# A change to a kernel

A Trainium2 kernel in raw Bass. Each change is traced through the code before it is run; then its result is given, and at the end why.

## The inputs

From the reference program:

~~~python
D_MODEL = 1024
BATCH = 1
SEQ = 1024
DEPTH = 2
DEC_BATCH = 8
DEC_SEQ = 16
PAST_LEN = 512
CHUNK = 64
Q_BLOCK = 128
N_A = DEPTH // 2
N_B = DEPTH - N_A
M_HEADS = 4
M_DK = D_MODEL // (2 * M_HEADS)
M_DV = D_MODEL // M_HEADS
M_QK = M_HEADS * M_DK
M_V = M_HEADS * M_DV
M_PROJ = 2 * M_QK + M_V + D_MODEL + 2 * M_HEADS
DA_HEADS = 8
DA_DH = D_MODEL // (2 * DA_HEADS)
DA_Q = DA_HEADS * 2 * DA_DH
FFN_HIDDEN = -(-8 * D_MODEL // (3 * 256)) * 256
N_BUCKETS = 32
MAX_DISTANCE = 128
EPS = 1e-6
kernel_name = 'yoco_mlstm_diffattn_stream_step'
_drawn_inputs = setup_inputs
def setup_inputs(seed: int = 0) -> dict:
    key = jax.random.key(seed)
    ks = jax.random.split(key, 32)
    nrm = lambda k, shape, s=1.0: jax.random.normal(k, shape, jnp.float32) * s
    D = D_MODEL
    b_gate = jnp.concatenate([nrm(ks[10], (N_A, M_HEADS), 0.1),
                              3.0 + 3.0 * jax.random.uniform(ks[11], (N_A, M_HEADS), jnp.float32)], axis=-1)
    return {
        'x_prompt': nrm(ks[0], (BATCH, SEQ, D)),
        'x_sample': nrm(ks[1], (DEC_BATCH, DEC_SEQ, D)),
        'state_C': nrm(ks[2], (N_A, DEC_BATCH, M_HEADS, M_DV, M_DK), 0.5),
        'state_n': nrm(ks[3], (N_A, DEC_BATCH, M_HEADS, M_DK)),
        'state_m': nrm(ks[4], (N_A, DEC_BATCH, M_HEADS)),
        'cache_k': nrm(ks[5], (DEC_BATCH, PAST_LEN, DA_HEADS, 2, DA_DH)),
        'cache_v': nrm(ks[6], (DEC_BATCH, PAST_LEN, DA_HEADS, 2 * DA_DH)),
        'norm_g': 1.0 + nrm(ks[7], (DEPTH, 4, D), 0.02),
        'mlstm_w_in': nrm(ks[8], (N_A, D, M_PROJ), D ** -0.5),
        'mlstm_b_gate': b_gate,
        'mlstm_g_head': 1.0 + nrm(ks[12], (N_A, M_HEADS, M_DV), 0.02),
        'mlstm_w_out': nrm(ks[13], (N_A, M_V, D), M_V ** -0.5),
        'kv_g': 1.0 + nrm(ks[14], (D,), 0.02),
        'kv_w': nrm(ks[15], (D, 2 * DA_Q), D ** -0.5),
        'rel_bias': nrm(ks[16], (N_BUCKETS, DA_HEADS), 0.5),
        'diff_w_q': nrm(ks[17], (N_B, D, DA_Q), D ** -0.5),
        'diff_lam_q1': nrm(ks[18], (N_B, DA_DH), 0.1),
        'diff_lam_k1': nrm(ks[19], (N_B, DA_DH), 0.1),
        'diff_lam_q2': nrm(ks[20], (N_B, DA_DH), 0.1),
        'diff_lam_k2': nrm(ks[21], (N_B, DA_DH), 0.1),
        'diff_g_head': 1.0 + nrm(ks[22], (N_B, 2 * DA_DH), 0.02),
        'diff_w_o': nrm(ks[23], (N_B, DA_Q, D), DA_Q ** -0.5),
        'ffn_w_in': nrm(ks[24], (DEPTH, D, 2 * FFN_HIDDEN), D ** -0.5),
        'ffn_w_out': nrm(ks[25], (DEPTH, FFN_HIDDEN, D), FFN_HIDDEN ** -0.5),
    }
def setup_inputs(seed=0):
    import zlib
    import numpy as np
    out = dict(_drawn_inputs(seed))
    spreads = {}
    factors = {'kv_g': 2.873, 'diff_g_head': 6.0}
    for name, (base, spread) in spreads.items():
        noise = np.random.default_rng([zlib.crc32(name.encode()), seed]).standard_normal(out[name].shape)
        drawn = base * np.exp(spread * noise) if base else spread * noise
        out[name] = __import__('jax').numpy.asarray(drawn.astype(out[name].dtype))
    for name, factor in factors.items():
        out[name] = (out[name] * factor).astype(out[name].dtype)
    return out
~~~

## The kernel

This version passes the check below. Parts that the changes do not touch are left out, as marked.

~~~python
from contextlib import ExitStack
import math
import numpy as np
import concourse.bass as bass
from concourse import mybir
F32 = mybir.dt.float32
F32R = mybir.dt.float32r
ALU = mybir.AluOpType
ACT = mybir.ActivationFunctionType
AX_X = mybir.AxisListType.X
P = 128
D = 1024
SEQ = 1024
NB = 8
SL = 16
PAST = 512
T = SEQ + NB * SL
NT = T // P
KT = D // P
TC = 384
NC = T // TC
TQ = T // 4
# ... lines 23 to 26 left out
FF = 2816
FG = FF // 256
NBUCK = 32
# ... lines 30 to 35 left out
C_ID, C_ONE, C_MP, C_MS = 0, 128, 256, 384
# ... lines 37 to 69 left out
def bucket_onehot():
    rel = np.arange(TBL) - (NEAR - 1)
    half = NBUCK // 2
# ... lines 73 to 78 left out
UNITS = {"gates": 1, "q_m": 4, "k_m": 4, "v_m": 8, "o_m": 8, "out_m": 8, "ffn0": 6 * FG,
         "q_a": 8, "k_a": 8, "v_a": 8, "out_a": 8, "ffn1": 6 * FG}
GROUPS = {"norm_in": 1, "gates": 1, "q_m": 4, "k_m": 4, "v_m": 8, "o_m": 8, "out_m": 8,
          "post0": 1, "ffn0": 12 * FG, "post1": 1, "q_a": 8, "k_a": 8, "v_a": 8,
          "out_a": 8, "post2": 1, "ffn1": 12 * FG, "post3": 1}
def starts(sizes):
    at, out = 0, {}
    for name, n in sizes.items():
        out[name] = at
        at += n
    out["end"] = at
    return out
U0 = starts(UNITS)
G0 = starts(GROUPS)
SPLITS = ["in", "out_m", "ffn0", "q_a", "kv_a", "out_a", "ffn1"]
# ... lines 94 to 103 stand in the diff
          y_prompt, y_sample, p_C, p_n, p_m, p_k, p_v, s_C, s_n, s_m, s_k, s_v):
    ctx = ExitStack()
    with ctx, nc.allow_non_contiguous_dma(reason="a few gates, stabilisers and tables of rows"):
        def sem(name):
            return ctx.enter_context(nc.semaphore(name))
        base = -(-nc.sbuf_base // 32) * 32
        FB = KT * T * 4
        def at(name, off, shape, dt=F32):
# ... lines 112 to 121 left out
        F0 = at("F0", base, [P, KT, T])
        F1 = at("F1", base + FB, [P, KT, T])
        XB = base + 2 * FB
        XHI = at("XHI", XB, [P, KT, T], F32R)
        XLO = at("XLO", XB + FB, [P, KT, T], F32R)
        keep = Region(base + 4 * FB, nc.sbuf_usable_end)
        WRAW = [keep(f"WRAW{s}", [P, 8, P]) for s in range(2)]
        WHI = [keep(f"WHI{s}", [P, 8, P], F32R) for s in range(2)]
        WLO = [keep(f"WLO{s}", [P, 8, P], F32R) for s in range(2)]
        CST = keep("CST", [P, C_N])
        GROW = keep("GROW", [81, P])
        GALL = keep("GALL", [P, 81])
        GN = GALL[:, 0:64].rearrange("p (l n k) -> p l n k", l=2, n=4)
# ... lines 135 to 137 left out
        EPSC = keep("EPSC", [P, 1])
        ZERO = keep("ZERO", [P, 8])
        BG = keep("BG", [36, 1])
        RS = keep("RS", [P, T])
        HALF = keep("HALF", [P, DH])
        VT = RS
        RT = keep("RT", [P, NT])
        W = (keep.at, nc.sbuf_usable_end)
        r = Region(*W)
        ACC = r("ACC", [P, T])
        SQ = [r(f"SQ{i}", [P, T]) for i in range(2)]
# ... lines 149 to 151 left out
        ACCX = r("ACCX", [P, T])
        SQX = [r(f"SQX{i}", [P, T]) for i in range(2)]
# ... lines 154 to 157 left out
        HHI = r("HHI", [P, 2, T], F32R)
        HLO = r("HLO", [P, 2, T], F32R)
# ... lines 160 to 176 left out
        COL = r("COL", [P, P])
# ... lines 178 to 193 left out
        QM = r("QM", [P, NB, P])
# ... lines 195 to 244 left out
        PS = ctx.enter_context(nc.psum_tensor("PS", [P, 8, 512], F32))
        def G(o):
            s = o % 2
            return PS[:, 3 * s:3 * s + 3, 0:TC]
# ... lines 249 to 252 left out
        ones = CST[:, C_ONE:C_ONE + P]
# ... lines 254 to 274 left out
        w_split = sem("w_split")
        unit_free = sem("unit_free")
        group_ready = sem("group_ready")
        group_free = [sem(f"group_free{s}") for s in range(2)]
        x_hi = sem("x_hi")
        x_split = sem("x_split")
# ... lines 281 to 287 left out
        sq_ready = sem("sq_ready")
        sq_used = sem("sq_used")
        acc_ready = sem("acc_ready")
        rt_ready = sem("rt_ready")
        rs_ready = sem("rs_ready")
        res_mul = sem("res_mul")
        pre_sum = sem("pre_sum")
        pre_rt = sem("pre_rt")
# ... lines 296 to 302 stand in the diff
        gate_act = sem("gate_act")
        nt_tr = sem("nt_tr")
# ... lines 305 to 309 left out
        hh_ready = sem("hh_ready")
        h_ready = sem("h_ready")
        def bc(ap, n):
            return bass.AP(ap.tensor, ap.offset, [list(x) for x in ap.ap] + [[0, n]])
# ... lines 314 to 321 stand in the diff
        B_KN, B_R, B_S, B_NUM, B_SMALL = 6, 2, 3, 4, 7
        X_N, X_COL, X_CTN = 64, 128, 256
# ... lines 324 to 368 left out
        CI, CA, CM, CW = 0, 32, 64, 96
# ... lines 370 to 761 left out
        def low_plain(dve, low, which):
            src, n = (F0, 1) if which == "m" else (F1, 5)
# ... lines 764 to 832 left out
            return P1[n % 2] if j else P0[n % 3]
        def table_sp(sp):
# ... lines 835 to 841 stand in the diff
                for h in range(4):
                    for j in range(2):
                        p0 = 32 * h + SL * j
                        sp.dma_start(BS[p0:p0 + SL, hg, :], bass.AP(TB.tensor, (4 * hg + h) * TBL + P - SL, [[1, SL], [1, 144]])
                                     ).then_inc(at_const, 16)
            for n, v in enumerate((lam_q1, lam_k1, lam_q2, lam_k2)):
                sp.dma_start(LQ[:, n, :], bass.AP(v.tensor, v.offset, [[0, P], [1, 64]])).then_inc(at_const, 16)
        def attention_sp(sp):
            sp.wait_ge(nsv_sent, VSTORED)
# ... lines 851 to 905 left out
        def attention_pe(pe):
# ... lines 907 to 929 left out
            def out_half(c):
                i, half = c // 2, c % 2
# ... lines 932 to 998 left out
            def s_scores(m):
# ... lines 1000 to 1004 left out
                for h in range(4):
                    r0 = 32 * h
                    pe.matmul(PS[r0:r0 + 32, 4, :], QZ[:, b, 4 * hg + h, :], KTS[:, h, :], start=True, stop=True,
                              tile_position=(0, r0))
# ... lines 1009 to 1264 left out
        def store_y_pe(pe):
            def turn(n):
# ... lines 1267 to 1276 left out
                dst = y_pair(kind, i)
# ... lines 1278 to 1326 left out
        def _(sp):
# ... lines 1328 to 1339 left out
            def load(par, u, src):
                sp.wait_ge(w_split, u + 1)
                dst = WRAW[par][:, :, :]
                if src.shape[1] == 2:
                    dst = dst.rearrange("p (k m) c -> p k (m c)", k=2)
# ... lines 1345 to 1349 left out
            def columns(name, view, col0=0):
                u0 = U0[name]
# ... lines 1352 to 1354 left out
            def ffn(name):
                layer, u0 = FFN_L[name], U0[name]
                fi = f_in[:, layer]
                fo = f_out[:, layer]
                par = [(u0 + 1 + n) % 2 for n in range(2)]
                load(u0 % 2, u0, fi[:, :, 0:P])
                def group(g, last):
                    u = u0 + 1 + 6 * g
                    load(par[0], u, fi[:, :, bass.ds(FF + 256 * g, P)])
                    load(par[1], u + 1, fi[:, :, bass.ds(P + 256 * g, P)])
                    load(par[0], u + 2, fi[:, :, bass.ds(FF + P + 256 * g, P)])
                    k = 3
                    if not last:
                        load(par[1], u + 3, fi[:, :, bass.ds(256 + 256 * g, P)])
                        k = 4
                    for j in range(2):
                        src = fo[:, bass.ds(g, 1), :, j * 512:(j + 1) * 512]
                        load(par[(k + j) % 2], u + k + j, src.rearrange("p a k m -> p (a k) m"))
                with sp.Fori(0, FG - 1) as g:
                    group(g, False)
                group(FG - 1, True)
# ... lines 1376 to 1394 left out
        def _(pool):
# ... lines 1396 to 1404 left out
            def split(par, u, landed):
# ... lines 1406 to 1411 left out
            def pair(first, i):
                for j in range(2):
                    par = (first + j) % 2
# ... lines 1415 to 1440 left out
            single(U0["ffn1"] + 1)
            pool.wait_ge(f1_dead, 2)
            pool.memset(F1[:, :, :], 0.0).then_inc(f1_zero, 1)
            run(U0["ffn1"] + 2, 64)
# ... lines 1445 to 1454 stand in the diff
                if signals is None:
                    signals = first
                for c in range(NC):
                    mm = pe.matmul(out[:, c, :], wh, rhs_hi[:, chunk(c)], start=first, stop=False)
                    if signals and c == 0:
                        mm.then_inc(unit_free, 1)
                for c in range(NC):
                    pe.matmul(out[:, c, :], wh, rhs_lo[:, chunk(c)], start=False, stop=False)
                for c in range(NC):
                    mm = pe.matmul(out[:, c, :], wl, rhs_hi[:, chunk(c)], start=False, stop=last)
                return mm
            def unit_in(u, upar, o0, ostep, i, split=None, between=None):
                pe.wait_ge(w_split, u + 3)
# ... lines 1468 to 1508 stand in the diff
                for j in range(2):
                    mm = pe.matmul(PS[:, 6 + j, 0:TQ], ones[32 * j:32 * j + 1, :], RQ[32 * j:32 * j + 1, :], start=True, stop=True)
                mm.then_inc(pre_bc, 1)
            def spread_last(norm):
                n = PRES.index(norm)
                pe.wait_ge(pre_cp, 2 * n + 1)
# ... lines 1515 to 1521 stand in the diff
                    for j in range(first, 2):
# ... lines 1523 to 1530 stand in the diff
                    pe.wait_ge(group_free[par], o // 2 + 2 + i)
                    pe.wait_ge(nt_cp, 2 * (first + n) + 1 + 2 * 2 * i)
# ... lines 1533 to 1535 left out
                def turn_last(n, i):
                    pe.wait_ge(nt_cp, 2 * (first + n) + 2 + 2 * 2 * i)
                    pe.transpose(PS[:, 6, 0:P], vt[:, tile(NT - 1)], ident).then_inc(nt_tr, 1)
                def unit(j, i, turns, split=None):
# ... lines 1540 to 1545 left out
                    unit_in(u0 + j + 2 * i, (u0 + j) % 2, o, 2, i, split, between).then_inc(group_ready, 1)
                unit(0, 0, False, split)
                unit(1, 0, True)
                with pe.Fori(1, UNITS[name] // 2) as i:
                    unit(0, i, True)
                    unit(1, i, True)
# ... lines 1552 to 1573 stand in the diff
                    for k in range(first, n):
                        unit_in(u + k, par[k % 2], o0 + 1 + k, 12, g).then_inc(group_ready, 1)
                    for j in range(2):
                        upar = par[(n + j) % 2]
                        pe.wait_ge(w_split, u + n + j + 3)
                        order = [(m, k) for m in range(4) for k in range(2)]
                        if last and j == 0:
# ... lines 1581 to 1591 stand in the diff
                with pe.Fori(1, FG - 1) as g:
                    group(g, False)
                group(FG - 1, True)
# ... lines 1595 to 1613 left out
            for t in range(NT):
                mm = pe.matmul(G(G0["norm_in"])[:, t // 3, (t % 3) * P:(t % 3 + 1) * P], bc(RT[:, t], P), ident, start=True, stop=True)
                if t == 0:
                    mm.then_inc(unit_free, 1)
            mm.then_inc(group_ready, 1)
            first_two(0, G0["gates"], 0)
            linear("q_m", begun=1)
            linear("k_m")
# ... lines 1622 to 1671 stand in the diff
                act.activation(RQ[:, :], PS[:, 7, 0:TQ], ACT.Ln, bias=EPSC[:, 0:1], scale=1.0 / D)
                act.drain()
# ... lines 1674 to 1692 stand in the diff
            def evacuate(name, dst, fn=ACT.Copy, scale=1.0):
                o0, n = G0[name], GROUPS[name]
                with act.Fori(0, n // 2) as i:
                    for j in range(2):
                        act.wait_ge(group_ready, o0 + j + 1 + 2 * i)
                        out = dst[:, bass.ds(j + 2 * i, 1), :].rearrange("p a (c t) -> p (a c) t", c=NC)
                        act.activation(out, G(o0 + j), fn, scale=scale).then_inc(group_free[(o0 + j) % 2], 1)
# ... lines 1700 to 1717 left out
            def ffn(name):
                l = FFN_L[name]
                def gate(n):
                    act.wait_ge(sg_raw, n)
                    act.activation(SG[:, :, :], SG[:, :, :], ACT.Silu)
                    act.drain().then_inc(sg_ready, 1)
                def hidden(t, n):
                    act.wait_ge(hf_ready, n + 1)
                    act.activation(HHI[:, t, :].rearrange("p (c t) -> p c t", c=NC), HF[:, :, :], ACT.Copy).then_inc(hh_ready, 1)
                h0 = 2 * FG * l
                gate(1 + h0)
                def group(g, last):
                    hidden(0, h0 + 1 + 2 * g)
                    gate(h0 + 2 + 2 * g)
                    hidden(1, h0 + 2 + 2 * g)
                    if not last:
                        gate(h0 + 3 + 2 * g)
                with act.Fori(0, FG - 1) as g:
                    group(g, False)
                group(FG - 1, True)
            def load_x(i):
                src = xp[:, i, :] if i < NT - 1 else xs
# ... lines 1740 to 1753 left out
            act.dma_start(XS, F0[:, :, :]).then_inc(x_saved, 16)
            act.wait_ge(w_split, 2)
            act.activation(RT[:, :], RT[:, :], ACT.Ln, bias=EPSC[:, 0:1], scale=1.0 / D)
            act.drain()
            act.activation(RT[:, :], RT[:, :], ACT.Exp, scale=-0.5).then_inc(rt_ready, 1)
            act.wait_ge(group_ready, G0["norm_in"] + 1)
            act.activation(RS[:, :].rearrange("p (c t) -> p c t", c=NC), G(G0["norm_in"]), ACT.Copy
                           ).then_inc(group_free[G0["norm_in"] % 2], 1)
            act.drain().then_inc(rs_ready, 1)
# ... lines 1763 to 1769 stand in the diff
            act.activation(BR[:, :], LF[:, :], ACT.Abs)
            act.drain()
            act.activation(BR[:, :], BR[:, :], ACT.Exp, scale=-1.0)
            act.drain()
            act.activation(BR[:, :], BR[:, :], ACT.Ln, bias=CST[0:MH, C_ONE:C_ONE + 1]).then_inc(gate_act, 1)
# ... lines 1775 to 1777 left out
            act.activation(ROWS[0:MH, :], LF[:, :], ACT.Exp).then_inc(gate_act, 1)
            act.wait_ge(gate_dve, 3)
            act.activation(ROWS[64:64 + MH, :], BR[:, :], ACT.Exp, scale=-1.0)
            act.activation(ROWS[96:96 + MH, :], LF[:, :], ACT.Exp).then_inc(gate_act, 1)
            act.dma_start(p_m.rearrange("a b h -> h (a b)"), BR[:, SEQ - 1:SEQ]).then_inc(m_out, 16)
            act.dma_start(s_m.rearrange("a b h -> h (a b)"), BR[:, SEQ + SL - 1::SL]).then_inc(m_out, 16)
            evacuate("k_m", F1[:, 4:8, :], scale=DK ** -0.5)
            values("v_m", NSV, vsc[:, 0:NT - 1, :], vsc[:, NT - 1, :], 0)
            act.wait_ge(x_saved, 16)
            evacuate("o_m", F0, ACT.Sigmoid)
# ... lines 1788 to 1819 stand in the diff
        def _(dve):
            def add_squares(name, k, acc, sq):
                if k == 0 or k == KT - 1:
                    return
                dve.wait_ge(sq_ready, squares_ready(name, k))
                dve.drain()
                if k == 1:
                    dve.tensor_tensor(acc[:, :], sq[0][:, :], sq[1][:, :], ALU.add).then_inc(sq_used, 2)
                else:
# ... lines 1829 to 1838 stand in the diff
                    dve.drain()
                    dve.scalar_tensor_tensor(XN[k % 2][:, :], F0[:, k, :], gain(k), RS[:, :], ALU.mult,
                                             ALU.mult).then_inc(xn_ready, 1)
                    if k:
# ... lines 1843 to 1860 stand in the diff
                    for j in range(2):
                        dve.wait_ge(group_ready, o0 + j + 1 + 2 * i)
                        out = F1[:, bass.ds(j + 2 * i, 1), :].rearrange("p a (c t) -> p (a c) t", c=NC)
                        dve.scalar_tensor_tensor(out, G(o0 + j), 0.125, RS[:, :].rearrange("p (c t) -> p c t", c=NC), ALU.mult,
                                                 ALU.mult).then_inc(group_free[(o0 + j) % 2], 1)
# ... lines 1866 to 1877 left out
            def ffn(name):
# ... lines 1879 to 1897 left out
                def group(g, last):
# ... lines 1899 to 1902 left out
                    if not last:
                        gate(o0 + 4, g, 12)
                    n = 3 if last else 4
# ... lines 1906 to 1914 stand in the diff
                            add_squares(POSTS[1 + 2 * l], m - 1, ACCX, SQX)
                gate(o0, 0, 0)
                scaled_gate(h0 + 1)
                with dve.Fori(0, FG - 1) as g:
# ... lines 1919 to 1970 left out
            for sample in (False, True):
                n = SL if sample else P
                v = by_chunk(RR, sample)
                dve.tensor_tensor(by_chunk(LF, sample), by_chunk(IG, sample), bc(v[:, :, n - 1], n), ALU.subtract)
            dve.drain().then_inc(gate_dve, 1)
            mlstm_dve(dve)
            low_plain(dve, low, "m")
# ... lines 1978 to 1990 stand in the diff
                low_gain(4, k, lambda k: GKV[:, k:k + 1])
            dve.wait_ge(x_saved, 32)
            evacuate_values("k_a", UNITS["v_m"], F0)
            evacuate_values("v_a", UNITS["v_m"] + UNITS["k_a"])
            attention_dve(dve)
            low_plain(dve, low, "a")
# ... lines 1997 to 2004 stand in the diff
            store_y_dve(dve)
_INS = ['x_prompt', 'x_sample', 'state_C', 'state_n', 'state_m', 'cache_k', 'cache_v', 'norm_g', 'mlstm_w_in',
# ... lines 2007 to 2027 left out
~~~

## The check

Each version is built for the chip and then run in the instruction-level simulator with its race detector on. The run must end, and the outputs must be finite and agree with the reference within bounds. A version can fail by a data race, a semaphore race, a deadlock, NaN or inf, wrong values, a read of memory that it has not written, or a refusal by the build. The simulator fills memory that was never written with NaN and refuses most reads of bytes that still belong to an earlier tile.

## Change 1, to the kernel above

~~~diff
--- before.py
+++ after.py
@@ -94,10 +94,16 @@
 POSTS = ["post0", "post1", "post2", "post3"]
 PRES = ["pre0", "pre1", "pre2"]
 NORMS = ["norm_in", "post0", "pre0", "post1", "pre1", "post2", "pre2", "post3"]
-def squares_ready(name, k):
-    return KT * (NORMS.index(name) - 1) + k + 1
-def squares_used(name, k):
-    return (KT - 1) * (NORMS.index(name) - 1) + k + 1
+NCK = NC * KT
+SQ_AT = starts({n: NCK if n in PRES else KT if n == "post3" else KT - 1 + NC for n in POSTS[:1] + [
+    m for p in zip(PRES, POSTS[1:]) for m in p]})
+USED_AT = starts({n: NCK - 1 if n in PRES else KT - 1 for n in list(SQ_AT)[:-1]})
+X_AT = starts({n: NCK if n in ("ffn0", "q_a", "ffn1") else KT for n in SPLITS})
+RS_AT = starts({n: 2 if n in POSTS else 1 for n in NORMS})
+def squares_ready(name, n):
+    return SQ_AT[name] + n + 1
+def squares_used(name, n):
+    return USED_AT[name] + n + 1
 def build(nc, x_prompt, x_sample, state_C, state_n, state_m, cache_k, cache_v, norm_g, mlstm_w_in,
           mlstm_b_gate, mlstm_g_head, mlstm_w_out, kv_g, kv_w, rel_bias, diff_w_q, lam_q1, lam_k1,
           lam_q2, lam_k2, diff_g_head, diff_w_o, ffn_w_in, ffn_w_out, consts, resets, onehot,
@@ -296,7 +302,10 @@
         pre_bc = sem("pre_bc")
         pre_cp = sem("pre_cp")
         sg_raw = sem("sg_raw")
-        res_ready = [sem("res_even"), sem("res_odd")]
+        res_ready = sem("res_ready")
+        last_part = sem("last_part")
+        post_part = sem("post_part")
+        f1_part = sem("f1_part")
         f1_dead = sem("f1_dead")
         f1_zero = sem("f1_zero")
         gate_dve = sem("gate_dve")
@@ -314,8 +323,10 @@
         def rep(ap, n):
             a = [list(x) for x in ap.ap]
             return bass.AP(ap.tensor, ap.offset, [a[0], [0, n]] + a[1:])
-        def updated(eng, n, k):
-            eng.wait_ge(res_ready[k % 2], n * KT // 2 + k // 2 + 1)
+        def updated(eng, name, step):
+            eng.wait_ge(res_ready, NCK * PRES.index(name) + step + 1)
+        def chunk(c):
+            return slice(c * TC, (c + 1) * TC)
         FFN_L = {"ffn0": 0, "ffn1": 1}
         def tile(i):
             return slice(i * P, (i + 1) * P)
@@ -835,7 +846,7 @@
             sp.wait_ge(tb_cp, 1)
             sp.dma_start(TB, TBS[:, :]).then_inc(tb_out, 16)
         def tables_sp(sp):
-            sp.wait_ge(x_split, 5 * KT)
+            sp.wait_ge(x_split, X_AT["out_a"])
             sp.wait_ge(tb_out, 16)
             sp.dma_start(RAWB[:, :, :], bass.AP(TB.tensor, 0, [[1, P], [TBL, DH], [1, NEAR]])).then_inc(at_const, 16)
             for hg in range(2):
@@ -1445,10 +1456,18 @@
             store_y_pool(pool)
         @blocks.tensor
         def _(pe):
-            def chunk(c):
-                return slice(c * TC, (c + 1) * TC)
             def free_wait(o0, step, i):
                 pe.wait_ge(group_free[o0 % 2], o0 // 2 + 1 + (step // 2) * i)
+            def three_late(out, par, kt, m, rhs_hi, rhs_lo, low_ready):
+                wh = WHI[par][:, kt, m:m + P]
+                wl = WLO[par][:, kt, m:m + P]
+                for w in (wh, wl):
+                    for c in range(NC):
+                        pe.matmul(out[:, c, :], w, rhs_hi[:, chunk(c)], start=False, stop=False)
+                pe.wait_ge(h_ready, low_ready)
+                for c in range(NC):
+                    mm = pe.matmul(out[:, c, :], wh, rhs_lo[:, chunk(c)], start=False, stop=True)
+                return mm
             def three(out, par, kt, m, rhs_hi, rhs_lo, first, last, signals=None):
                 wh = WHI[par][:, kt, m:m + P]
                 wl = WLO[par][:, kt, m:m + P]
@@ -1468,41 +1487,71 @@
                 free_wait(o0, ostep, i)
                 for k in range(KT):
                     if split is not None:
-                        pe.wait_ge(x_split, KT * split + k + 1)
+                        pe.wait_ge(x_split, X_AT[SPLITS[split]] + k + 1)
                     if between is not None:
                         between(k)
                     mm = three(G(o0), upar, k, 0, XHI[:, k, :], XLO[:, k, :], k == 0, k == KT - 1)
                 return mm
-            def first_two(u, o, split, norm=None):
+            def first_two(u, o, split):
                 pe.wait_ge(w_split, u + 4)
                 free_wait(o, 0, 0)
                 free_wait(o + 1, 0, 0)
                 lag = 3
                 for step in range(KT + lag):
-                    if norm is not None and step == KT + lag - 1:
-                        spread_root(norm)
                     for j, k in ((0, step), (1, step - lag)):
                         if not 0 <= k < KT:
                             continue
                         if j == 0:
-                            pe.wait_ge(x_split, KT * split + k + 1)
+                            pe.wait_ge(x_split, X_AT[SPLITS[split]] + k + 1)
                         mm = three(G(o + j), (u + j) % 2, k, 0, XHI[:, k, :], XLO[:, k, :], k == 0, k == KT - 1,
                                    j == 1 and step == KT)
                         if k == KT - 1:
                             mm.then_inc(group_ready, 1)
-                    if norm is not None and step < KT:
+            def three_part(out, par, kt, m, rhs_hi, rhs_lo, c, first, last, signals=False):
+                wh = WHI[par][:, kt, m:m + P]
+                wl = WLO[par][:, kt, m:m + P]
+                mm = pe.matmul(out[:, c, :], wh, rhs_hi[:, chunk(c)], start=first, stop=False)
+                if signals:
+                    mm.then_inc(unit_free, 1)
+                pe.matmul(out[:, c, :], wh, rhs_lo[:, chunk(c)], start=False, stop=False)
+                return pe.matmul(out[:, c, :], wl, rhs_hi[:, chunk(c)], start=False, stop=last)
+            def first_two_parts(u, o, split, norm, post):
+                pe.wait_ge(w_split, u + 4)
+                free_wait(o, 0, 0)
+                lag = 2
+                for step in range(NCK + lag):
+                    for j, n in ((0, step), (1, step - lag)):
+                        if not 0 <= n < NCK:
+                            continue
+                        c, k = divmod(n, KT)
+                        if j == 0:
+                            pe.wait_ge(x_split, X_AT[SPLITS[split]] + n + 1)
+                        elif n == 0:
+                            pe.wait_ge(rs_ready, RS_AT[post] + 1)
+                        elif n == KT:
+                            free_wait(o + 1, 0, 0)
+                        mm = three_part(G(o + j), (u + j) % 2, k, 0, XHI[:, k, :], XLO[:, k, :], c, k == 0, k == KT - 1,
+                                        j == 1 and step == NCK)
+                        if n == NCK - 1:
+                            mm.then_inc(group_ready, 1)
+                    if 1 <= step < NCK:
+                        token_sums(norm, step - 1)
+                    if step == NCK - 1:
                         token_sums(norm, step)
-                if norm is not None:
-                    spread_last(norm)
-            def token_sums(norm, k):
+                spread_root(norm)
+                spread_last(norm)
+            def token_sums(norm, step):
                 n = PRES.index(norm)
-                pe.wait_ge(sq_ready, squares_ready(norm, k))
-                if k == 0 and n:
+                c, k = divmod(step, KT)
+                pe.wait_ge(sq_ready, squares_ready(norm, step))
+                if step == 0 and n:
                     pe.wait_ge(pre_cp, 2 * n)
+                q = TC // 4
                 for j in range(4):
-                    mm = pe.matmul(PS[32 * j:32 * j + 32, 7, 0:TQ], ones[:, 0:32], SQ[k % 2][:, TQ * j:TQ * (j + 1)],
-                                   start=k == 0, stop=k == KT - 1, tile_position=(0, 32 * j))
-                mm.then_inc(sq_used if k < KT - 1 else pre_sum, 1)
+                    mm = pe.matmul(PS[32 * j:32 * j + 32, 7, q * c:q * (c + 1)], ones[:, 0:32],
+                                   SQ[k % 2][:, TC * c + q * j:TC * c + q * (j + 1)],
+                                   start=step == 0, stop=k == KT - 1, tile_position=(0, 32 * j))
+                mm.then_inc(sq_used if step < NCK - 1 else pre_sum, 1)
             def spread_root(norm):
                 n = PRES.index(norm)
                 pe.wait_ge(pre_rt, n + 1)
@@ -1515,7 +1564,17 @@
                 for j in range(2, 4):
                     mm = pe.matmul(PS[:, 4 + j, 0:TQ], ones[32 * j:32 * j + 1, :], RQ[32 * j:32 * j + 1, :], start=True, stop=True)
                 mm.then_inc(pre_bc, 1)
-            def linear(name, split=None, begun=0):
+            def last_unit(u, o, post, acc, sq):
+                pe.wait_ge(w_split, u + 3)
+                free_wait(o, 0, 0)
+                for c in range(NC):
+                    for k in range(KT):
+                        if c and k == KT // 2:
+                            norm_sum(post, c - 1, acc, sq)
+                        mm = three_part(G(o), u % 2, k, 0, XHI[:, k, :], XLO[:, k, :], c, k == 0, k == KT - 1, c == k == 0)
+                    mm.then_inc(last_part if c < NC - 1 else group_ready, 1)
+                norm_sum(post, NC - 1, acc, sq)
+            def linear(name, split=None, begun=0, post=None):
                 u0, o0 = U0[name], G0[name]
                 n = UNITS[name]
                 def two(i, first, split):
@@ -1523,8 +1582,12 @@
                         unit_in(u0 + j + 2 * i, (u0 + j) % 2, o0 + j, 2, i, split if j == 0 else None).then_inc(group_ready, 1)
                 if begun < 2:
                     two(0, begun, split)
-                with pe.Fori(1, n // 2) as i:
+                with pe.Fori(1, n // 2 - (post is not None)) as i:
                     two(i, 0, None)
+                if post is not None:
+                    i = n // 2 - 1
+                    unit_in(u0 + 2 * i, u0 % 2, o0, 2, i).then_inc(group_ready, 1)
+                    last_unit(u0 + n - 1, o0 + n - 1, post, ACC, SQ[1])
             def values(name, first, split=None, vt=VT):
                 u0, o0 = U0[name], G0[name]
                 def turn(par, o, n, i):
@@ -1552,22 +1615,26 @@
                 n = UNITS[name] - 1
                 turn((o0 + n) % 2, o0 + n, n, 0)
                 turn_last(n, 0)
-            def norm_sum(name, acc, sq):
+            def norm_sum(name, c, acc, sq):
                 o = G0[name]
-                free_wait(o, 0, 0)
-                pe.wait_ge(acc_ready, POSTS.index(name) + 1)
-                for c in range(NC):
-                    mm = pe.matmul(G(o)[:, c, :], ones, acc[:, chunk(c)], start=True, stop=False)
-                    if c == 0:
-                        mm.then_inc(unit_free, 1)
-                pe.wait_ge(sq_ready, squares_ready(name, KT - 1))
-                for c in range(NC):
-                    mm = pe.matmul(G(o)[:, c, :], ones, sq[:, chunk(c)], start=False, stop=True)
-                mm.then_inc(group_ready, 1)
-            def ffn(name, split, norm):
+                if c == 0:
+                    free_wait(o, 0, 0)
+                    pe.wait_ge(acc_ready, POSTS.index(name) + 1)
+                mm = pe.matmul(G(o)[:, c, :], ones, acc[:, chunk(c)], start=True, stop=False)
+                if c == NC - 1:
+                    mm.then_inc(unit_free, 1)
+                pe.wait_ge(sq_ready, squares_ready(name, KT - 1 + c))
+                mm = pe.matmul(G(o)[:, c, :], ones, sq[:, chunk(c)], start=False, stop=True)
+                mm.then_inc(post_part if c < NC - 1 else group_ready, 1)
+            def ffn(name, split, norm, post):
                 u0, o0 = U0[name], G0[name]
-                first_two(u0, o0, split, norm)
+                first_two_parts(u0, o0, split, norm, post)
                 par = [(u0 + 1 + n) % 2 for n in range(2)]
+                def last_block(out, upar, m):
+                    for c in range(NC):
+                        for k in range(2):
+                            mm = three_part(out, upar, 4 * k + m, 0, HHI[:, k, :], HLO[:, k, :], c, k == 0, k == 1)
+                        mm.then_inc(last_part if c < NC - 1 else group_ready, 1)
                 def group(g, last, first=0):
                     u = u0 + 1 + 6 * g
                     n = 3 if last else 4
@@ -1581,11 +1648,22 @@
                             order = [(0, 0), (1, 0), (0, 1), (1, 1)] + order[4:]
                         for at, (m, k) in enumerate(order):
                             o = o0 + 1 + n + 4 * j + m
-                            if j == 0 and (m, k) in ((0, 0), (0, 1)):
+                            late = last and j == 0 and (m, k) == (0, 1)
+                            if late:
+                                pe.wait_ge(hh_ready, 2 * g + (1 + k + 2 * FG * FFN_L[name]))
+                            elif j == 0 and (m, k) in ((0, 0), (0, 1)):
                                 pe.wait_ge(h_ready, 2 * g + (1 + k + 2 * FG * FFN_L[name]))
                             if k == 0:
                                 free_wait(o, 12, g)
-                            mm = three(G(o), upar, 4 * k + m, 0, HHI[:, k, :], HLO[:, k, :], k == 0, k == 1, at == 0)
+                            if last and name == "ffn0" and j == 1 and m == 3:
+                                if k == 0:
+                                    last_block(G(o), upar, m)
+                                continue
+                            if late:
+                                mm = three_late(G(o), upar, 4 * k + m, 0, HHI[:, k, :], HLO[:, k, :],
+                                                2 * g + (1 + k + 2 * FG * FFN_L[name]))
+                            else:
+                                mm = three(G(o), upar, 4 * k + m, 0, HHI[:, k, :], HLO[:, k, :], k == 0, k == 1, at == 0)
                             if k == 1:
                                 mm.then_inc(group_ready, 1)
                 group(0, False, 1)
@@ -1622,50 +1700,120 @@
             values("v_m", 0)
             linear("o_m")
             mlstm_pe(pe)
-            linear("out_m", 1)
-            norm_sum("post0", ACC, SQ[1])
-            ffn("ffn0", 2, "pre0")
-            norm_sum("post1", ACCX, SQX[1])
-            first_two(U0["q_a"], G0["q_a"], 3, "pre1")
+            linear("out_m", 1, post="post0")
+            ffn("ffn0", 2, "pre0", "post0")
+            for c in range(NC):
+                norm_sum("post1", c, ACCX, SQX[1])
+            first_two_parts(U0["q_a"], G0["q_a"], 3, "pre1", "post1")
             linear("q_a", begun=2)
             values("k_a", UNITS["v_m"], 4, VTA)
             values("v_a", UNITS["v_m"] + UNITS["k_a"], None, VTA)
             attention_pe(pe)
-            linear("out_a", 5)
-            norm_sum("post2", ACC, SQ[1])
-            ffn("ffn1", 6, "pre2")
+            linear("out_a", 5, post="post2")
+            ffn("ffn1", 6, "pre2", "post2")
             store_y_pe(pe)
         @blocks.scalar
         def _(act):
-            def squares(name, src, ready=None, sq=SQ, gain=None):
-                for k in range(KT):
-                    if ready is not None:
-                        ready(k)
+            def squares(name, src, ready, sq, n=KT, gain=None):
+                for k in range(n):
+                    ready(k)
                     if squares_used(name, k - 2) > 0:
                         act.wait_ge(sq_used, squares_used(name, k - 2))
                     act.activation(sq[k % 2][:, :], src[:, k, :], ACT.Square).then_inc(sq_ready, 1)
                     if gain is not None:
                         act.activation(src[:, k, :], src[:, k, :], ACT.Copy, scale=gain(k)).then_inc(y_gain, 1)
-            def root(name):
-                o, n = G0[name], NORMS.index(name)
-                act.wait_ge(group_ready, o + 1)
-                act.activation(RS[:, :].rearrange("p (c t) -> p c t", c=NC), G(o), ACT.Ln, bias=EPSC[:, 0:1],
-                               scale=1.0 / D).then_inc(group_free[o % 2], 1)
+            def root_table():
+                act.activation(RT[:, 0:1], EPSC[:, :], ACT.Ln, bias=EPSC[:, 0:1])
+            def root(name, part):
+                o, n = G0[name], POSTS.index(name)
+                if part == 0:
+                    act.wait_ge(post_part, 2 * n + 1)
+                    src, dst = G(o)[:, 0:1, :], RS[:, 0:TC]
+                else:
+                    act.wait_ge(group_ready, o + 1)
+                    src, dst = G(o)[:, 1:NC, :], RS[:, TC:T]
+                a = act.activation(dst.rearrange("p (c t) -> p c t", t=TC), src, ACT.Ln, bias=EPSC[:, 0:1], scale=1.0 / D)
+                if part:
+                    a.then_inc(group_free[o % 2], 1)
                 act.drain()
-                act.activation(RS[:, :], RS[:, :], ACT.Exp, scale=-0.5).then_inc(rs_ready, 1)
+                act.activation(dst, dst, ACT.Exp, scale=-0.5).then_inc(rs_ready, 1)
             def evacuate_squares(name, norm):
                 o0 = G0[name]
-                def two(i):
-                    for j in range(2):
+                def two(i, n=2):
+                    for j in range(n):
                         act.wait_ge(group_ready, o0 + j + 1 + 2 * i)
-                        if not isinstance(i, int):
+                        if not (isinstance(i, int) and i == 0):
                             act.wait_ge(sq_used, squares_used(norm, j - 2) + 2 * i)
                         act.activation(SQ[j][:, :].rearrange("p (c t) -> p c t", c=NC), G(o0 + j), ACT.Square).then_inc(sq_ready, 1)
                         out = F1[:, bass.ds(j + 2 * i, 1), :].rearrange("p a (c t) -> p (a c) t", c=NC)
                         act.activation(out, G(o0 + j), ACT.Copy).then_inc(group_free[(o0 + j) % 2], 1)
                 two(0)
-                with act.Fori(1, GROUPS[name] // 2) as i:
+                with act.Fori(1, GROUPS[name] // 2 - 1) as i:
                     two(i)
+                two(GROUPS[name] // 2 - 1, 1)
+            def last_group(name, norm, c):
+                o = G0[name] + KT - 1
+                if c == 0:
+                    act.wait_ge(sq_used, squares_used(norm, KT - 3))
+                if c < NC - 1:
+                    act.wait_ge(last_part, 2 * POSTS.index(norm) + c + 1)
+                else:
+                    act.wait_ge(group_ready, o + 1)
+                act.activation(SQ[1][:, chunk(c)], G(o)[:, c, :], ACT.Square).then_inc(sq_ready, 1)
+                a = act.activation(F1[:, KT - 1, chunk(c)], G(o)[:, c, :], ACT.Copy)
+                if c == NC - 1:
+                    a.then_inc(group_free[o % 2], 1)
+            def after_linear(name, post, pre, gain):
+                evacuate_squares(name, post)
+                last_group(name, post, 0)
+                root_table()
+                root(post, 0)
+                last_group(name, post, 1)
+                high_part(pre, 0, gain)
+                square_part(pre, 0)
+                last_group(name, post, 2)
+                rest_of_norm(post, pre, gain)
+            def after_ffn(post, pre, gain):
+                def ready(k):
+                    o = G0[post] - KT + k
+                    act.wait_ge(group_free[o % 2], o // 2 + 2)
+                squares(post, F1, ready, SQX, KT - 1)
+                for c in range(NC):
+                    if c == 0:
+                        act.wait_ge(sq_used, squares_used(post, KT - 3))
+                    if c < NC - 1:
+                        act.wait_ge(f1_part, c + 1)
+                    else:
+                        ready(KT - 1)
+                    act.activation(SQX[1][:, chunk(c)], F1[:, KT - 1, chunk(c)], ACT.Square).then_inc(sq_ready, 1)
+                root_table()
+                root(post, 0)
+                high_part(pre, 0, gain)
+                square_part(pre, 0)
+                rest_of_norm(post, pre, gain)
+            def high_part(name, step, gain):
+                c, k = divmod(step, KT)
+                updated(act, name, step)
+                act.activation(XHI[:, k, chunk(c)], F0[:, k, chunk(c)], ACT.Copy, scale=gain(k)).then_inc(x_hi, 1)
+            def square_part(name, step):
+                c, k = divmod(step, KT)
+                if k >= 2:
+                    act.wait_ge(sq_used, squares_used(name, step - 2))
+                elif c == 0:
+                    act.wait_ge(sq_used, USED_AT[name])
+                act.activation(SQ[k % 2][:, chunk(c)], F0[:, k, chunk(c)], ACT.Square).then_inc(sq_ready, 1)
+            def rest_of_norm(post, pre, gain):
+                for step in (1, 2):
+                    high_part(pre, step, gain)
+                    square_part(pre, step)
+                high_part(pre, 3, gain)
+                root(post, 1)
+                for step in range(4, NCK):
+                    high_part(pre, step, gain)
+                    square_part(pre, step - 1)
+                square_part(pre, NCK - 1)
+                root_table()
+                pre_root(pre)
             def pre_root(name):
                 n = PRES.index(name)
                 act.wait_ge(pre_sum, n + 1)
@@ -1674,19 +1822,15 @@
                 act.activation(RQ[:, :], RQ[:, :], ACT.Exp, scale=-0.5).then_inc(pre_rt, 1)
                 for half in range(2):
                     act.wait_ge(pre_bc, 2 * n + half + 1)
-                    act.activation(RS[:, 2 * TQ * half:2 * TQ * (half + 1)].rearrange("p (b t) -> p b t", b=2), PS[:, 6:8, 0:TQ],
-                                   ACT.Copy).then_inc(pre_cp, 1)
+                    for b in range(2):
+                        j = 2 * half + b
+                        a = act.activation(RS[:, :].rearrange("p (c j t) -> p c j t", c=NC, j=4)[:, :, j, :],
+                                           PS[:, 6 + b, 0:TQ].rearrange("p (c t) -> p c t", c=NC), ACT.Copy)
+                    a.then_inc(pre_cp, 1)
                 act.drain().then_inc(rs_ready, 1)
             def high_gain(gain):
                 for k in range(KT):
                     act.activation(XHI[:, k, :], F0[:, k, :], ACT.Copy, scale=gain(k)).then_inc(x_hi, 1)
-            def high_squares(name, gain):
-                for k in range(KT):
-                    updated(act, PRES.index(name), k)
-                    act.activation(XHI[:, k, :], F0[:, k, :], ACT.Copy, scale=gain(k)).then_inc(x_hi, 1)
-                    if squares_used(name, k - 2) > 0:
-                        act.wait_ge(sq_used, squares_used(name, k - 2))
-                    act.activation(SQ[k % 2][:, :], F0[:, k, :], ACT.Square).then_inc(sq_ready, 1)
             def high(src):
                 for k in range(KT):
                     act.activation(XHI[:, k, :], src[:, k, :], ACT.Copy).then_inc(x_hi, 1)
@@ -1763,7 +1907,7 @@
             for k in range(KT):
                 act.wait_ge(xn_ready, k + 1)
                 act.activation(XHI[:, k, :], XN[k % 2][:, :], ACT.Copy).then_inc(x_hi, 1)
-            act.wait_ge(x_split, KT)
+            act.wait_ge(x_split, X_AT["out_m"])
             act.dma_start(RR[:, :], resets).then_inc(m_out, 16)
             act.dma_start(M0[:, 9:9 + NB], state_m.rearrange("a b h -> h (a b)")).then_inc(m_out, 16)
             act.wait_ge(gate_dve, 1)
@@ -1788,32 +1932,23 @@
             act.wait_ge(m_out, 64)
             mlstm_act(act)
             high_plain(act, high, "m")
-            act.wait_ge(x_split, 2 * KT)
+            act.wait_ge(x_split, X_AT["ffn0"])
             act.dma_start(F0[:, :, :], XS).then_inc(x_back, 16)
-            evacuate_squares("out_m", "post0")
-            root("post0")
-            high_squares("pre0", lambda k: GN[:, 0, 2, k:k + 1])
-            pre_root("pre0")
+            after_linear("out_m", "post0", "pre0", lambda k: GN[:, 0, 2, k:k + 1])
             ffn("ffn0")
-            squares("post1", F1, lambda k: act.wait_ge(group_free[(G0["post1"] - KT + k) % 2], (G0["post1"] - KT + k) // 2 + 2), SQX)
-            root("post1")
-            high_squares("pre1", lambda k: GN[:, 1, 0, k:k + 1])
+            after_ffn("post1", "pre1", lambda k: GN[:, 1, 0, k:k + 1])
             act.dma_start(XS, F0[:, :, :]).then_inc(x_saved, 16)
-            pre_root("pre1")
             act.wait_ge(group_ready, G0["k_a"])
             high_gain(lambda k: GKV[:, k:k + 1])
             values("k_a", NSA, kp, ks, UNITS["v_m"], True)
             values("v_a", NSA, vp, vs, UNITS["v_m"] + UNITS["k_a"], True)
             attention_act(act)
             high_plain(act, high, "a")
-            act.wait_ge(x_split, 6 * KT)
+            act.wait_ge(x_split, X_AT["ffn1"])
             act.dma_start(F0[:, :, :], XS).then_inc(x_back, 16)
-            evacuate_squares("out_a", "post2")
-            root("post2")
-            high_squares("pre2", lambda k: GN[:, 1, 2, k:k + 1])
-            pre_root("pre2")
+            after_linear("out_a", "post2", "pre2", lambda k: GN[:, 1, 2, k:k + 1])
             ffn("ffn1")
-            squares("post3", F1, lambda k: act.wait_ge(group_free[(G0["post3"] - KT + k) % 2], (G0["post3"] - KT + k) // 2 + 2), SQX,
+            squares("post3", F1, lambda k: act.wait_ge(group_free[(G0["post3"] - KT + k) % 2], (G0["post3"] - KT + k) // 2 + 2), SQX, KT,
                     lambda k: GN[:, 1, 3, k:k + 1])
             store_y_act(act)
         @blocks.vector
@@ -1829,10 +1964,10 @@
                     dve.tensor_tensor(acc[:, :], acc[:, :], sq[k % 2][:, :], ALU.add).then_inc(sq_used, 1)
                 if k == KT - 2:
                     dve.drain().then_inc(acc_ready, 1)
-            def rstd(name):
-                dve.wait_ge(rs_ready, NORMS.index(name) + 1)
+            def rstd(name, part=0):
+                dve.wait_ge(rs_ready, RS_AT[name] + part + 1)
             def low(n, k, src):
-                dve.wait_ge(x_hi, KT * n + k + 1)
+                dve.wait_ge(x_hi, X_AT[SPLITS[n]] + k + 1)
                 dve.tensor_tensor(XLO[:, k, :], src, XHI[:, k, :].bitcast(F32), ALU.subtract).then_inc(x_split, 1)
             def norm_split(n, gain):
                 for k in range(KT):
@@ -1843,18 +1978,30 @@
                         low(n, k - 1, XN[(k - 1) % 2][:, :])
                 low(n, KT - 1, XN[(KT - 1) % 2][:, :])
             def low_gain(n, k, gain):
-                dve.wait_ge(x_hi, KT * n + k + 1)
+                dve.wait_ge(x_hi, X_AT[SPLITS[n]] + k + 1)
                 dve.scalar_tensor_tensor(XLO[:, k, :], F0[:, k, :], gain(k), XHI[:, k, :].bitcast(F32), ALU.mult,
                                          ALU.subtract).then_inc(x_split, 1)
-            def residual_split(n, post, pre):
+            def residual_split(n, name, post, pre):
+                def low_part(step):
+                    c, k = divmod(step, KT)
+                    dve.wait_ge(x_hi, X_AT[SPLITS[n]] + step + 1)
+                    dve.scalar_tensor_tensor(XLO[:, k, chunk(c)], F0[:, k, chunk(c)], pre(k), XHI[:, k, chunk(c)].bitcast(F32),
+                                             ALU.mult, ALU.subtract).then_inc(x_split, 1)
+                lag = 2
                 dve.drain()
-                for k in range(KT):
-                    dve.scalar_tensor_tensor(F1[:, k, :], F1[:, k, :], post(k), RS[:, :], ALU.mult, ALU.mult)
-                    if k:
-                        low_gain(n, k - 1, pre)
+                for step in range(NCK):
+                    c, k = divmod(step, KT)
+                    if step == 0:
+                        rstd(name, 0)
+                    if step == KT:
+                        rstd(name, 1)
+                    dve.scalar_tensor_tensor(F1[:, k, chunk(c)], F1[:, k, chunk(c)], post(k), RS[:, chunk(c)], ALU.mult, ALU.mult)
+                    if step >= lag:
+                        low_part(step - lag)
                     dve.drain()
-                    dve.tensor_tensor(F0[:, k, :], F0[:, k, :], F1[:, k, :], ALU.add).then_inc(res_ready[k % 2], 1)
-                low_gain(n, KT - 1, pre)
+                    dve.tensor_tensor(F0[:, k, chunk(c)], F0[:, k, chunk(c)], F1[:, k, chunk(c)], ALU.add).then_inc(res_ready, 1)
+                for step in range(NCK - lag, NCK):
+                    low_part(step)
             def evacuate_queries():
                 o0 = G0["q_a"]
                 with dve.Fori(0, GROUPS["q_a"] // 2) as i:
@@ -1906,9 +2053,18 @@
                     dve.wait_ge(f1_zero, l + 1)
                     for m in range(KT):
                         o = o0 + 1 + n + m
-                        dve.wait_ge(group_ready, o + 1 + 12 * g)
-                        f = F1[:, m, :].rearrange("p (c t) -> p c t", c=NC)
-                        dve.tensor_tensor(f, f, G(o), ALU.add).then_inc(group_free[o % 2], 1)
+                        if last and l == 0 and m == KT - 1:
+                            for c in range(NC - 1):
+                                dve.wait_ge(last_part, 2 * POSTS.index("post1") + c + 1)
+                                f = F1[:, m, chunk(c)]
+                                dve.tensor_tensor(f, f, G(o)[:, c, :], ALU.add).then_inc(f1_part, 1)
+                            dve.wait_ge(group_ready, o + 1 + 12 * g)
+                            f = F1[:, m, chunk(NC - 1)]
+                            dve.tensor_tensor(f, f, G(o)[:, NC - 1, :], ALU.add).then_inc(group_free[o % 2], 1)
+                        else:
+                            dve.wait_ge(group_ready, o + 1 + 12 * g)
+                            f = F1[:, m, :].rearrange("p (c t) -> p c t", c=NC)
+                            dve.tensor_tensor(f, f, G(o), ALU.add).then_inc(group_free[o % 2], 1)
                         if m == 1 and not last:
                             scaled_gate(h0 + 3 + 2 * g)
                         if last and m:
@@ -1978,13 +2134,11 @@
             dve.wait_ge(x_back, 16)
             for k in range(KT):
                 add_squares("post0", k, ACC, SQ)
-            rstd("post0")
-            residual_split(2, lambda k: GN[:, 0, 1, k:k + 1], lambda k: GN[:, 0, 2, k:k + 1])
+            residual_split(2, "post0", lambda k: GN[:, 0, 1, k:k + 1], lambda k: GN[:, 0, 2, k:k + 1])
             dve.drain().then_inc(f1_dead, 1)
             rstd("pre0")
             ffn("ffn0")
-            rstd("post1")
-            residual_split(3, lambda k: GN[:, 0, 3, k:k + 1], lambda k: GN[:, 1, 0, k:k + 1])
+            residual_split(3, "post1", lambda k: GN[:, 0, 3, k:k + 1], lambda k: GN[:, 1, 0, k:k + 1])
             rstd("pre1")
             evacuate_queries()
             for k in range(KT):
@@ -1997,8 +2151,7 @@
             dve.wait_ge(x_back, 32)
             for k in range(KT):
                 add_squares("post2", k, ACC, SQ)
-            rstd("post2")
-            residual_split(6, lambda k: GN[:, 1, 1, k:k + 1], lambda k: GN[:, 1, 2, k:k + 1])
+            residual_split(6, "post2", lambda k: GN[:, 1, 1, k:k + 1], lambda k: GN[:, 1, 2, k:k + 1])
             dve.drain().then_inc(f1_dead, 1)
             rstd("pre2")
             ffn("ffn1")
~~~

### Trace

1. The hunks in order.
- Tables SQ_AT, USED_AT, X_AT and RS_AT replace the uniform count formulas.
- Semaphores: `res_ready` becomes one; `last_part`, `post_part` and `f1_part` are new. `updated` counts steps; `chunk` moves to the outer scope. `tables_sp` waits through X_AT.
- TensorE: `three_late`, `three_part` and `first_two_parts` (XHI, XLO by chunk; banks of G(o)); `token_sums` by chunk into bank 7; `last_unit`; `linear(post=)`; `norm_sum` per chunk; `last_block` and `late` in the ffn; new call order.
- ScalarE: `squares`, `root` in two parts, `last_group`, `after_linear`, `after_ffn`, `high_part`, `square_part`, `rest_of_norm`, a permuted RS copy in `pre_root`; X_AT waits.
- VectorE: `rstd` with a part, `low` and `low_gain` through X_AT, `residual_split` in 24 steps, F1's last block in three parts.

2. Tables, with NC=3, KT=8, NCK=24. SQ_AT: post0 at 0 (size 7+3=10), pre0 at 10 (24), post1 at 34 (10), pre1 at 44. USED_AT: post0 0 (7), pre0 7 (23), post1 30 (7), pre1 37. X_AT: in 0, out_m 8, ffn0 16, q_a 40, kv_a 64, out_a 72, ffn1 80. `tables_sp` now waits 72 in place of 5*8=40, which is the same point: the end of the kv_a split. RS_AT: norm_in 0, post0 1, pre0 3, post1 4. These add up.

3. Does `token_sums` lose sums by giving `start=step == 0` only? Each of its four matmuls writes bank 7 in its own quadrant, columns 96c to 96c+95. The first clears that bank × quadrant's bits; chunk 1's first matmul, with no start, meets clear bits and overwrites. The Trainium skill's PSUM page states exactly that: without `first_mm`, a clear bit means overwrite. The sums hold. The RS layout follows: quadrant j, column 96c+t is token 384c+96j+t, and `"p (c j t)"` in `pre_root` places it there.

4. `first_two_parts`: second group, o+1, shares its half of PSUM with the post group. At n=0 it waits `rs_ready` for part 0, which follows ScalarE's read of that group's bank for c=0; while n<8 it writes only that bank. At n=8 `free_wait(o + 1, 0, 0)` demands the part-1 release. Part 1 is issued after `high_part(pre, 3, gain)`, which needs VectorE steps 0 to 3 and only part 0 of RS. No cycle, no collision.

5. `last_part`: out_m makes 1 and 2, the ffn0 `last_block` 3 and 4, out_a 5 and 6. The waits `2 * POSTS.index(norm) + c + 1` give 1,2; then 3,4; then 5,6. Agreed. `post_part` likewise, two per post.

6. `sq_ready`, the counter shared by post and pre. In out_m, ScalarE's `evacuate_squares` makes seven increments: `two(0)` two, Fori 1 to 2 four, `two(3, 1)` one. Then `after_linear` runs:
 - `last_group(name, post, 0)`: 8.
 - `root(post, 0)`: none.
 - `last_group(name, post, 1)`: 9.
 - `high_part(pre, 0, gain)`, then `square_part(pre, 0)`, which ends `.then_inc(sq_ready, 1)`: 10.
 - `last_group(name, post, 2)`: 11.
What do the waits expect? `norm_sum` has `pe.wait_ge(sq_ready, squares_ready(name, KT - 1 + c))`. For post0: c=0 gives 8, c=1 gives 9, c=2 gives 0+9+1=10. For pre0 step 0, `squares_ready` is 10+0+1=11. So the tables assume that all three post chunks precede the first pre square, yet the program issues the pre square ahead of chunk 2.

7. Does something else order that read? TensorE in `last_unit` ends the c=2 loop with an increment of `group_ready`, then calls `norm_sum(post, NC - 1, acc, sq)`: a ones × ACC matmul, the wait for 10, and then `pe.matmul(G(o)[:, c, :], ones, sq[:, chunk(c)], ...)`, reading SQ[1] columns 768 to 1151. The writer is ScalarE's `act.activation(SQ[1][:, chunk(c)], G(o)[:, c, :], ACT.Square)` in `last_group(..., 2)`, which itself waits for that same `group_ready` and signals 11. TensorE waits for no 11 before the read, nor for `group_free` of out_m's last group in between. Its other waits in `norm_sum` (`free_wait` and `acc_ready`) sit at c=0. The write is thus not ordered before the read.

8. Could the read be ordered before the write, or 10 stay unreached until the write? The value 10 comes from `square_part(pre, 0)`, which needs `sq_used` 7 (VectorE's adds, already needed for `acc_ready`) and `res_ready` 1 (which follows part 0 of the root). Neither depends on `last_group` 2. ScalarE's queue is in order, so at 10 the chunk-2 square has not yet been issued past its own wait, or is just starting. No edge joins the two. What the read may then find in those columns is the square of block 5, the earlier tenant of SQ[1]; finite and wrong, while ScalarE overwrites it.

9. Does the same fault reach post1? `after_ffn` writes all three chunks of SQX[1] before `square_part(pre, 0)`; order 41 after seven, then 42, 43, 44, then 45 for pre1. Clean. Post2 through `after_linear("out_a", ...)` repeats the fault.

10. Remaining places, briefly. SQ[1] chunk 0 rewritten at pre step 1: `root(post, 0)` waited `post_part`, raised by the matmul that read it. Chunk 1 is rewritten at step 9, after `root(post, 1)` waited `group_ready`. F1 for k=7 chunk 0 is copied by `last_group` before part 0 of the root on the same queue, with a drain before the Exp that signals. `sq_used` changes its incrementing engine from VectorE to TensorE only after `act.wait_ge(sq_used, USED_AT[name])` and then `sq_ready`; no ambiguity. `three_late` waits `hh_ready` for HHI and `h_ready` before HLO; its bank was started by (0,0). The parts of `gate` and `scaled_gate` that feed those are left out.

11. Weighing. No deadlock turned up along the first path to out_m. The first fault met is the chunk-2 read of SQ[1] in post0's `norm_sum`, unordered with ScalarE's write on every schedule because the wait value 10 belongs to another increment. All the increments come from ScalarE in a fixed order, so it is the data and not the semaphore that races. Wrong values would follow, but the race detector meets the access first. Forecast: a data race.

Verdict before the run: it fails with a data race (chance of passing: 4 in 100).

### Result

The version failed with a data race.

~~~text
RaceCondition: Single-core race (core 0)
WRITE(SQ1_70) without proper synchronization with prior op READ(SQ1_70) which is PE instruction #3114, but this WRITE is only synchronized with PE instructions through #3112.
Prior Instruction I-3926 :  PE Matmult wait:S[sq_ready]>=10 out=[dt.float32@PS_set+1024:[[4096, 128], [1, 384]]] in=[dt.float32@SQ1_70_set+768:[[1152, 128], [1, 384]], dt.float32@CST_59_set+128:[[1362, 128], [1, 128]]] start_tensor_calc=False stop_tensor_calc=True tile_size=(128, 128) tile_position=(0, 0)  update:S[group_ready]++1
Current Instruction I-12101 : ACT Activation wait:S[group_ready]>=34 out=[dt.float32@SQ1_70_set+768:[[1152, 128], [1, 384]]] in=[dt.float32@PS_set+2560:[[4096, 128], [1, 384]], 0, 1, 0] func=ActivationFunctionType.Square  update:S[sq_ready]++1
~~~

## Trying a fix

Steps 6 to 8 found it: the message's PE read of SQ1 from column 768 waits `sq_ready` 10, and the ACT Square at `group_ready` 34 is `last_group(name, post, 2)`. That Square must make increment 10 and `square_part(pre, 0)` increment 11; `after_linear` serves post2 too.

~~~diff
--- before.py
+++ after.py
@@ -1771,6 +1771,6 @@
                 last_group(name, post, 1)
                 high_part(pre, 0, gain)
+                last_group(name, post, 2)
                 square_part(pre, 0)
-                last_group(name, post, 2)
                 rest_of_norm(post, pre, gain)
             def after_ffn(post, pre, gain):
~~~

The three chunks now signal 8, 9 and 10 and the first pre square 11, as SQ_AT assumes, so the last `norm_sum` reads SQ[1] after its write. `last_group` for chunk 2 needs only `group_ready`, which TensorE raises after waiting for 9, so no cycle forms. VectorE still gets `high_part(pre, 0, gain)` early. Counts and space stay the same. The remaining risk is a second fault in the ffn or in left-out lines, hidden until now. Chance of passing: 86 in 100.

The patched version stopped with an error in the simulator.

~~~text
RuntimeError: I-4035: start=False matmul into PS outside an open accumulation group in that PSUM bank (none started, already stopped, or the data belongs to another group): missing start=True?
~~~

### A second try, on top of the first

The race is gone: post0's sums now complete, and a fault that it hid shows. The message names PS but neither bank nor line. Of the printed matmuls after I-3926 one sort fits: `token_sums` of pre0 at step 8. Its flags are `start=step == 0, stop=k == KT - 1`, so each quadrant of bank 7 starts once, at step 0, and is stopped at step 7. Step 8, k=0 of chunk 1, then adds to new columns with no open group; step 16 would repeat it, and so would pre1 and pre2. Step 3 of the trace let clear bits stand for a start. A repair has to open one group per chunk. The chunks follow one another, so `start=k == 0` pairs with the present stop; delaying the stop would still leave chunk 1 unstarted.

~~~diff
--- before.py
+++ after.py
@@ -1551,5 +1551,5 @@
                     mm = pe.matmul(PS[32 * j:32 * j + 32, 7, q * c:q * (c + 1)], ones[:, 0:32],
                                    SQ[k % 2][:, TC * c + q * j:TC * c + q * (j + 1)],
-                                   start=step == 0, stop=k == KT - 1, tile_position=(0, 32 * j))
+                                   start=k == 0, stop=k == KT - 1, tile_position=(0, 32 * j))
                 mm.then_inc(sq_used if step < NCK - 1 else pre_sum, 1)
             def spread_root(norm):
~~~

Each chunk now opens at k=0 and stops at k=7. A later start clears the bits of bank 7 in its quadrant, but by the Trainium skill's PSUM page not the data, and the earlier chunk has stopped by then, so its sums remain. The kernel already packs started groups into one bank in `norm_in`. No count or wait changes. Later code, the split ffn tail and post1 above all, has not yet run in the simulator, so a further fault is possible. Chance of passing: 84 in 100.

The patched version passed the check.

The pass confirms the swap for post0 and post2 and the new start for all three pre sums; each edit answered one message. The patched version was not run on a chip. The swap cures the race. The new start meets the simulator's rule on groups; by the written-bits a chip would form the same sums with or without it. It gives up one overlap: the first pre square now follows chunk 2's post square. "A repair has to open one group per chunk" says more than the runs show: no run tried a delayed stop, with which bank 7's group would still be open at step 8.

## Why change 1 failed

The rule comes from the code: a count orders only what was issued before the increment that reaches it. Before the change, ScalarE squared all eight post blocks and then waited in `root` for the finished post sum before any pre square, so the shared counter followed the count formulas. A chip could be harmed: engines meet only through semaphores, by the Trainium skill's overview, so the sum could take block 5's old squares or half-written ones.

The second rule comes from the run's message: in the simulator, a matmul without start, issued as this kernel issues its own, must fall in an open accumulation group of its bank. Before the change `start=k == 0` opened one group over all columns, and `stop=k == KT - 1` closed it. The change kept that stop per chunk but started only the first chunk. On a chip, by the bits that step 3 follows, the later chunks would overwrite clear columns, so wrong sums are not shown there.

The trace in hindsight. The forecast was right. Step 6 decided it by counting the increments in issue order against the two waits; steps 7 and 8 showed that no other edge joins the read and the write. Step 9's second instance, post2 through `after_linear`, is gone in the patched version, since the swap is in the shared function.

Step 3 followed the written-bits but not the stop at the end of each chunk, so its "The sums hold" missed the refusal that the first try uncovered. Step 10 left `gate` and `scaled_gate` open because their lines are left out; the patched version's pass shows no fault there.

To carry over. When a shared counter's waits come from tables of phase offsets, list the producer's increments in issue order wherever phases are interleaved, and check that each awaited value is reached only after the write that the reader needs. When a sum is cut into chunks, check that each matmul without a start still falls in an open group of its bank.
